# A change to a kernel

A Trainium2 kernel in raw Bass. Each change is traced through the code before it is run; then its result is given, and at the end why.

## The inputs

From the reference program:

~~~python
D_MODEL = 1024
BATCH = 1
SEQ = 256
DEPTH = 1
CHUNK = 64
N_META = 16
Q_BLOCK = 128
N_PAD = Q_BLOCK - N_META
PREFIX = N_PAD + N_META
MIX_WIDTH = D_MODEL
RET_HEADS = 4
RET_DV = (MIX_WIDTH // 2) // RET_HEADS
RET_DK = RET_DV // 2
FOX_HEADS = 8
FOX_DH = (MIX_WIDTH // 2) // FOX_HEADS
D_FF = 2816
CONV_W = 3
ROPE_BASE = 10000.0
EPS = 1e-6
NEG = -1e30
RET_QK = RET_HEADS * RET_DK
RET_V = RET_HEADS * RET_DV
FOX_W = FOX_HEADS * FOX_DH
SPLIT_POINTS = (RET_QK, 2 * RET_QK, 2 * RET_QK + RET_V, 2 * RET_QK + 2 * RET_V,
                2 * RET_QK + 2 * RET_V + FOX_W, 2 * RET_QK + 2 * RET_V + 2 * FOX_W,
                2 * RET_QK + 2 * RET_V + 3 * FOX_W)
IN_WIDTH = 2 * RET_QK + 2 * RET_V + 3 * FOX_W + FOX_HEADS
DEPTH_2 = 2
SB_HEADS = 8
SB_HEAD_DIM = 64
SB_WIDTH = SB_HEADS * SB_HEAD_DIM
CONV_CH = D_MODEL // 2
CONV_K = 31
NORM_EPS = 1e-6
LN_EPS = 1e-5
IN_SIZES = [SB_WIDTH, SB_WIDTH, SB_WIDTH, CONV_CH, CONV_CH, D_MODEL, D_MODEL]
def setup_inputs(seed=0):
    out = dict(first_inputs(seed))
    for name, value in second_inputs(seed + 1).items():
        if name != "x":
            out[name + "_2"] = value
    return out
def setup_inputs(seed=0):
    import zlib
    import numpy as np
    out = dict(_drawn_inputs(seed))
    spreads = {}
    factors = {'ret_norm_g': 5.411,
     'ffn_norm_g': 3.419,
     'conv_b': 5.02,
     'conv_b_2': 3.576,
     'conv_ln_b_2': 6.626}
    for name, (base, spread) in spreads.items():
        noise = np.random.default_rng([zlib.crc32(name.encode()), seed]).standard_normal(out[name].shape)
        drawn = base * np.exp(spread * noise) if base else spread * noise
        out[name] = __import__('jax').numpy.asarray(drawn.astype(out[name].dtype))
    for name, factor in factors.items():
        out[name] = (out[name] * factor).astype(out[name].dtype)
    return out
~~~

## The kernel

This version passes the check below. Parts that the changes do not touch are left out, as marked.

~~~python
from contextlib import ExitStack
import numpy as np
import concourse.bass as bass
from concourse import mybir
F32 = mybir.dt.float32
F32R = mybir.dt.float32r
ALU = mybir.AluOpType
ACT = mybir.ActivationFunctionType
P = 128
D = 1024
DC = D // P
SEQ, META = 256, 16
T = META + SEQ
FF = 2816
FC = FF // P
LAYERS = 2
RET_H, RET_DK, RET_DV, CHUNK = 4, 64, 128, 64
FOX_H, FOX_DH = 8, 64
SB_H, SB_DH = 8, 64
CONV_W, CONV_K = 3, 31
CC = 4
T_A, T_B = META - CONV_W + 1, META
PAD = 112
EPS, LN_EPS, NEG = 1e-6, 1e-5, -1e30
S8 = DC * P
HALF = FC // 2
S11 = HALF * P
BLK = [(0, 128), (128, 256), (256, 272)]
SB_AT = [0, 272, 416]
SBW = 432
FOX_AT = [0, 128, 384]
FOXW = 656
FOX_BLK = [(128, 0, 128), (128, 128, 256), (16, 384, 272)]
RET_FROM = [0, 80, 208]
RET_AT = [0, 272, 464]
RETW = 528
G_QKV1, G_WO1, G_UP1, G_DN1 = 0, 6, 8, 19
G_LAYER = 23
L_UPA, L_DNA, L_MIX, L_AC, L_WO, L_UPB, L_DNB = 0, 11, 15, 24, 26, 28, 39
PER_LAYER = 43
N_UP, N_DN, N_WO, N_QKV1, N_MIX, N_AC = 11, 4, 2, 6, 9, 2
# ... lines 42 to 46 left out
PRM_G = 0
PRM_RETG = 80
# ... lines 49 to 52 left out
PRM_LNG = PRM_CB2 + LAYERS * CC
PRM_LNB = PRM_LNG + LAYERS * CC
PRM_N = PRM_LNB + LAYERS * CC
# ... lines 56 to 77 left out
SC_N = max(SC1_N, SC2_N, o)
G_GLU, G_V, G_QK = 8, 12, 20
SB_FROM = 14
LN_FROM = 27
# ... lines 82 to 95 left out
TAPS = tap_plan()
FOX_FROM = 7
RET_S, RET_T, RET_V = 18, 20, 21
WARM_UP = 6
FV, FQ, FK, RQ, RK, RV, RG = 0, 4, 5, 12, 14, 16, 20
ROTQ, ROTK, RET_O, RET_VAR = 0, 2, 12, 4
VV, QQ, GSB, GCV = 0, 4, 8, 16
def build(nc, hT, meta2, w8, w11, wff, fbias, prm_d, cst1_d, cst_d, outT):
    ctx = ExitStack()
    with ctx:
        def sb(name, shape, dt=F32):
            return ctx.enter_context(nc.sbuf_tensor(name, shape, dt))
        def sem(name):
            return ctx.enter_context(nc.semaphore(name))
        raw = sb("raw", [P, 4, S11])
        whi = sb("whi", [P, 4, S11], F32R)
        wlo = sb("wlo", [P, 4, S11], F32R)
        h = sb("h", [P, DC, T])
        xh = sb("xh", [P, DC, T], F32R)
        xl = sb("xl", [P, DC, T], F32R)
        ah = sb("ah", [P, FC, T], F32R)
        al = sb("al", [P, FC, T], F32R)
        proj = sb("proj", [P, 24, T])
        vT = sb("vT", [P, 3, 512])
        scr = sb("scr", [P, SC_N])
        prm = sb("prm", [P, PRM_N])
        cst = sb("cst", [P, 3 * P + SBW])
        m2 = sb("m2", [P, DC, META])
        acc = sb("acc", [P, T])
        sq = sb("sq", [P, 2, T])
        rinv = sb("rinv", [P, T])
        warm = sb("warm", [P, 2])
        ones = cst[:, 0:P]
        ident = cst[:, P:2 * P]
        trige = cst[:, 2 * P:3 * P]
        unseen = cst[:, 3 * P:3 * P + SBW]
        def s1(name):
            a, n = SC1[name]
            return scr[:, a:a + n]
        def s2(name):
            a, n = SC2[name]
            return scr[:, a:a + n]
# ... lines 138 to 152 left out
        W = [ctx.enter_context(nc.psum_tensor(f"W{i}", [P, 512], F32)) for i in range(4)]
        X = [ctx.enter_context(nc.psum_tensor(f"X{i}", [P, 512], F32)) for i in range(4)]
# ... lines 155 to 183 left out
        v2_mm, v2_ready = sem("v2_mm"), sem("v2_ready")
# ... lines 185 to 194 left out
        def split_base(p):
            return 8 * p if isinstance(p, int) and p <= 2 else 8 * p - 8
        POOL_ALL, SHARED = (0, 1, 2, 3), (0, 2)
        def ahead(j, own, nxt):
            return (0, 3, *own) if j == 0 else (1, j - 1, *nxt)
        K8A, K8S, K11 = (S8, POOL_ALL), (S8, SHARED), (S11, SHARED)
        @block.sync
        def _(sp):
            def load(g, src, j, cols, first=False):
                if not first:
                    sp.wait_ge(hi_ready[j], g)
                    sp.wait_ge(lo_ready[j], g)
                sp.dma_start(raw[:, j, 0:cols], src).then_inc(raw_landed[j], 16)
            def slab8(n):
                return w8[bass.ds(n, 1), :, :].rearrange("a p c -> p (a c)")
            def slab11(n):
                return w11[bass.ds(n, 1), :, :].rearrange("a p c -> p (a c)")
            def loads(n, g, slab, first_slab, cols):
                with sp.Fori(0, n) as i:
                    for j in range(4):
                        load(g + i, slab(first_slab + 4 * i + j), j, cols)
# ... lines 216 to 246 left out
        def _(pool):
            def lo(g, j, cols):
                pool.wait_ge(hi_ready[j], g + 1)
                pool.tensor_tensor(wlo[:, j, 0:cols], raw[:, j, 0:cols], whi[:, j, 0:cols].bitcast(F32),
                                   ALU.subtract).then_inc(lo_ready[j], 1)
            def los(n, g, kind):
                cols, slots = kind
                with pool.Fori(0, n) as i:
                    for j in slots:
                        lo(g + i, j, cols)
# ... lines 257 to 262 left out
            with pool.Fori(0, LAYERS) as l:
                g = G_LAYER + PER_LAYER * l
                los(N_UP, g + L_UPA, K8S)
                los(N_DN, g + L_DNA, K11)
                los(N_MIX, g + L_MIX, K8A)
                los(N_AC, g + L_AC, K8A)
                los(N_WO, g + L_WO, K8S)
                los(N_UP, g + L_UPB, K8S)
                los(N_DN, g + L_DNB, K11)
        @block.scalar
        def _(act):
            def hi(g, j, cols, first=False):
                act.wait_ge(raw_landed[j], 16 * g + 16)
                if not first:
                    act.wait_ge(mm_done, 4 * g + j - 3)
                act.activation(whi[:, j, 0:cols], raw[:, j, 0:cols], ACT.Copy).then_inc(hi_ready[j], 1)
            def hi_ahead(g, j, own, nxt):
                dg, slot, cols, _ = ahead(j, own, nxt)
                hi(g + dg, slot, cols, first=isinstance(g, int) and g + dg == 0)
            def warm_up(func):
                act.activation(warm[:, 1:2], warm[:, 0:1], func)
            def sqrt_stat(p, t=0):
                act.wait_ge(var_ready, p + 1)
                act.activation(rinv[:, t:], rinv[:, t:], ACT.Sqrt).then_inc(sqrt_ready, 1)
            def split_x(p, m, t=0):
                act.activation(xh[:, bass.ds(m, 1), t:], h[:, bass.ds(m, 1), t:], ACT.Copy,
                               scale=prm[:, bass.ds(PRM_G + 8 * p + m, 1)]).then_inc(xh_ready, 1)
            def square(p, m, b, t=0):
                act.activation(sq[:, b, t:], h[:, bass.ds(m, 1), t:], ACT.Square).then_inc(sq_ready, 1)
            def ffn_up(g, f, own, nxt, conv=False):
                t = T_B if conv else 0
                def group(i, own, nxt):
                    for j in range(4):
                        b, c = j // 2, 2 * i + j // 2
                        hi_ahead(g + i, j, own, nxt)
                        if j % 2 == 0:
                            if conv:
                                act.wait_ge(conv_ready, c + 1)
                            else:
                                act.wait_ge(evac_done, 4 * (g + i) + j + 1)
                            act.activation(actv[:, b, t:], gate[:, b, 2 + t:T + 2], ACT.Silu).then_inc(act_ready, 1)
                        else:
                            act.wait_ge(prod_ready, FC * f + c + 1)
                            act.activation(ah[:, bass.ds(c, 1), t:], prod[:, b, t:], ACT.Copy).then_inc(ah_ready, 1)
                warm_up(ACT.Silu)
                with act.Fori(0, N_UP - 1) as i:
                    group(i, own, own)
                group(N_UP - 1, own, nxt)
            def residual_tail(p, m, b, n, t):
                act.wait_ge(acc_done, 8 * p + m - 1)
                act.wait_ge(evac_done, n)
                square(p, m, b, t)
                if not (isinstance(p, int) and p == 2):
                    split_x(p, m, t)
            def ffn_down(g, p, nxt, t=0):
                def group(i, nxt):
                    for j in range(4):
                        hi_ahead(g + i, j, K11, nxt)
                        if j % 2:
                            residual_tail(p, 2 * i + j // 2, j // 2, 4 * (g + i) + j + 1, t)
                act.preload_act_table_set("sqrt_and_others")
                with act.Fori(0, N_DN - 1) as i:
                    group(i, K11)
                group(N_DN - 1, nxt)
            def out_proj(g, p, own=K8S, t=0, rounded=0):
                act.preload_act_table_set("sqrt_and_others")
                for i in range(N_WO):
                    for j in range(4):
                        if 4 * i + j >= rounded:
                            hi_ahead(g + i, j, own, own if i < N_WO - 1 else K8S)
                        residual_tail(p, 4 * i + j, j % 2, 4 * (g + i) + j + 1, t)
# ... lines 334 to 344 left out
            def fox_exp(hd):
                act.wait_ge(fl_max, hd + 1)
                for b in range(3):
                    r, at, w = FOX_BLK[b]
                    act.activation(prob[0:r, hd % 2, at:at + w], prob[0:r, hd % 2, at:at + w], ACT.Exp,
                                   bias=nmx[0:r, hd % 2, b:b + 1],
                                   accum_out=rsum[0:r, hd % 2, b:b + 1]).then_inc(fl_exp, 1)
            def fox_probT(hd):
                act.wait_ge(ft_mm, hd + 1)
                if hd >= 1:
                    act.wait_ge(fo_mm, hd)
                act.activation(probT[:, 0:416], X[2][:, 0:416], ACT.Copy).then_inc(ft_ready, 1)
                act.activation(probT[0:16, 416:SBW], X[2][0:16, 416:SBW], ACT.Copy).then_inc(ft_ready, 1)
            def fox_hi(c):
                act.wait_ge(fo_mm, 2 * c + 2)
                act.activation(ah[:, CC + c, :], X[3][:, 0:T], ACT.Copy).then_inc(fo_hi, 1)
            def ret_decay(hd):
                if hd >= 2:
                    act.wait_ge(ro_mm, hd - 1)
                elif hd == 1:
                    act.wait_ge(rot_ready, 4)
                else:
                    act.wait_ge(c1_landed, 16)
                act.activation(decay[:, hd % 2, :], dist, ACT.Exp,
                               scale=float(np.log1p(-2.0 ** (-5.0 - hd)))).then_inc(rd_ready, 1)
            def ret_square(hd):
                act.wait_ge(ro_mm, hd + 1)
                act.activation(proj[:, RET_O + hd, :], X[2][:, 0:T], ACT.Copy).then_inc(ro_copy, 1)
                if hd >= 2:
                    act.wait_ge(rv_mm, hd - 1)
                act.activation(sq[:, hd % 2, :], X[2][:, 0:T], ACT.Square).then_inc(ro_sq, 1)
            def ret_sqrt(hd):
                act.wait_ge(rvar_ready, hd + 1)
                act.activation(proj[:, RET_VAR + hd, :], proj[:, RET_VAR + hd, :], ACT.Sqrt).then_inc(rsqrt_ready, 1)
            for s in range(4 * N_QKV1):
# ... lines 380 to 397 left out
                if s > RET_V:
                    ret_square(s - RET_V - 1)
                    ret_decay(s - RET_V + 1)
            hi_ahead(G_WO1, 0, K8A, K8A)
            act.preload_act_table_set("sqrt_and_others")
            ret_sqrt(0)
            ret_square(2)
            ret_square(3)
            for hd in range(1, RET_H):
                ret_sqrt(hd)
            act.wait_ge(evac_done, 4 * N_QKV1)
            act.activation(proj[:, RG:RG + 4, :], proj[:, RG:RG + 4, :], ACT.Silu).then_inc(rg_ready, 1)
            for hd in range(RET_H):
                act.wait_ge(ro_ready, hd + 1)
                act.activation(ah[:, hd, :], proj[:, RET_O + hd, :], ACT.Copy).then_inc(ro_hi, 1)
            out_proj(G_WO1, 1, K8A, T_A, rounded=1)
            sqrt_stat(1, T_A)
            ffn_up(G_UP1, 0, K8S, K11, conv=True)
            ffn_down(G_DN1, 2, K8S, T_B)
            sqrt_stat(2, T_B)
            for m in range(DC):
                act.wait_ge(trans_done, m + 2)
                split_x(3, m)
            for m in range(DC):
                act.wait_ge(acc_done, 8 * 3 + m - 1)
                square(3, m, m % 2)
            def mixer(g, l, p):
                def soften(hd):
                    n = 3 * (SB_H * l + hd)
                    act.wait_ge(z_mm, SB_H * l + hd + 1)
                    if hd:
                        act.wait_ge(keep_ready, SB_H * l + hd)
                    act.activation(soft, X[hd % 2][:, 0:SBW], ACT.Abs).then_inc(soft_step, 1)
                    act.wait_ge(soft_step, n + 1)
                    act.activation(soft, soft, ACT.Exp, scale=-1.0).then_inc(soft_step, 1)
                    act.wait_ge(soft_step, n + 2)
                    act.activation(soft, soft, ACT.Ln, bias=1.0).then_inc(soft_step, 1)
                def weights(hd):
                    act.wait_ge(arg_ready, SB_H * l + hd + 1)
                    act.activation(attn, attn, ACT.Exp).then_inc(attn_ready, 1)
                def out_hi(c):
                    act.wait_ge(o_mm, SB_H * l + 2 * c + 2)
                    act.activation(ah[:, c, :], X[2][:, 0:T], ACT.Copy).then_inc(o_hi, 1)
                for s in range(4 * N_MIX):
# ... lines 442 to 452 left out
                    if s == LN_FROM + 6:
                        act.wait_ge(ln_var, l + 1)
                        act.activation(acc[:, :], acc[:, :], ACT.Sqrt).then_inc(ln_sqrt, 1)
                        act.preload_act_table_set("silu_and_others")
                    if s == LN_FROM + 8:
                        for c in range(CC):
                            act.wait_ge(ln_norm, CC * l + c + 1)
                            act.activation(y[:, c, :], y[:, c, :], ACT.Silu, scale=prm[:, bass.ds(PRM_LNG + CC * l + c, 1)],
                                           bias=prm[:, bass.ds(PRM_LNB + CC * l + c, 1)]).then_inc(ln_silu, 1)
                        for c in range(CC):
                            act.wait_ge(ln_silu, CC * l + c + 1)
                            act.activation(ah[:, CC + c, :], y[:, c, :], ACT.Copy).then_inc(s_hi, 1)
                    hi_ahead(g + s // 4, s % 4, K8A, K8A)
                    if s < G_GLU and s % 2:
                        c = s // 2
                        act.wait_ge(evac_done, 4 * g + s + 1)
                        act.activation(proj[:, 4 + c, :], proj[:, 4 + c, :], ACT.Sigmoid).then_inc(glu_sig, 1)
                    if s == G_GLU:
                        act.preload_act_table_set("natural_log_exp_and_others")
                ga = g + N_MIX
                hi_ahead(ga, 0, K8A, K8A)
                act.wait_ge(evac_done, 4 * ga - DC)
                act.activation(proj[:, GSB:GSB + DC, :], proj[:, GSB:GSB + DC, :], ACT.Sigmoid).then_inc(sig_ready, 1)
                hi_ahead(ga, 1, K8A, K8A)
                act.wait_ge(evac_done, 4 * ga)
                act.activation(proj[:, GCV:GCV + DC, :], proj[:, GCV:GCV + DC, :], ACT.Sigmoid).then_inc(sig_ready, 1)
                hi_ahead(ga, 2, K8A, K8A)
                hi_ahead(ga, 3, K8A, K8A)
                for j in range(4):
                    hi_ahead(ga + 1, j, K8A, K8S)
                    for m in (2 * j, 2 * j + 1):
                        act.wait_ge(mix_ready, DC * l + m + 1)
                        act.activation(ah[:, DC + m, :], proj[:, GSB + m, :], ACT.Copy).then_inc(mix_hi, 1)
                out_proj(ga + N_AC, p)
            with act.Fori(0, LAYERS) as l:
                g, p = G_LAYER + PER_LAYER * l, 4 + 3 * l
                sqrt_stat(p - 1)
                ffn_up(g + L_UPA, 1 + 2 * l, K8S, K11)
                ffn_down(g + L_DNA, p, K8A)
                sqrt_stat(p)
                mixer(g + L_MIX, l, p + 1)
                sqrt_stat(p + 1)
                ffn_up(g + L_UPB, 2 + 2 * l, K8S, K11)
                ffn_down(g + L_DNB, p + 2, K8S)
            sqrt_stat(3 + 3 * LAYERS)
        @block.vector
        def _(dve):
            def lo_ahead(g, j, own, nxt):
                dg, slot, cols, pools = ahead(j, own, nxt)
                if slot not in pools:
                    dve.wait_ge(hi_ready[slot], g + dg + 1)
                    dve.tensor_tensor(wlo[:, slot, 0:cols], raw[:, slot, 0:cols], whi[:, slot, 0:cols].bitcast(F32),
                                      ALU.subtract).then_inc(lo_ready[slot], 1)
            def norm_factor(p, t=0):
                dve.wait_ge(stat_mm, p + 1)
                dve.tensor_scalar(rinv[:, t:], X[3][:, t:T], 1.0 / D, EPS, ALU.mult, ALU.add).then_inc(var_ready, 1)
                dve.wait_ge(sqrt_ready, p + 1)
                dve.reciprocal(rinv[:, t:], rinv[:, t:]).then_inc(r_ready, 1)
            def scaled(out, bank, n, t=0):
                dve.wait_ge(mm_done, n)
                return dve.tensor_tensor(out, W[bank][:, t:T], rinv[:, t:], ALU.mult)
            def take_lo(p, m, t=0):
                dve.wait_ge(xh_ready, split_base(p) + m + 1)
                dve.scalar_tensor_tensor(xl[:, bass.ds(m, 1), t:], h[:, bass.ds(m, 1), t:],
                                         prm[:, bass.ds(PRM_G + 8 * p + m, 1)],
                                         xh[:, bass.ds(m, 1), t:].bitcast(F32), ALU.mult, ALU.subtract).then_inc(xl_ready, 1)
            def add_square(p, m, b, t=0, first=False):
                dve.wait_ge(sq_ready, 8 * p + m + 1)
                dve.wait_ge(acc_zero, p + 1)
                if not first:
                    dve.wait_ge(acc_done, 8 * p + m)
                dve.tensor_tensor(acc[:, t:], acc[:, t:], sq[:, b, t:], ALU.add).then_inc(acc_done, 1)
            def residual(p, m, b, bank, n, slabs, coef, t):
                dve.wait_ge(mm_done, n)
                dve.scalar_tensor_tensor(h[:, bass.ds(m, 1), t:], W[bank][:, t:T], coef, h[:, bass.ds(m, 1), t:],
                                         ALU.mult, ALU.add).then_inc(evac_done, slabs)
                dve.wait_ge(evac_done, n)
                add_square(p, m, b, t)
                if not (isinstance(p, int) and p == 2):
                    take_lo(p, m, t)
            def clear_sum():
                dve.memset(acc[:, :], 0.0).then_inc(acc_zero, 1)
            def ffn_up(g, f, p, own, nxt, conv=False):
                ta, tb = (T_A, T_B) if conv else (0, 0)
                def group(i, own, nxt):
                    for j in range(4):
                        b, c = j // 2, 2 * i + j // 2
                        n = 4 * (g + i) + j + 1
                        if j == 0:
                            dve.wait_ge(r_ready, p + 1)
                        if j % 2 == 0:
                            scaled(gate[:, b, 2 + ta:T + 2], j, n, ta).then_inc(evac_done, 1)
                        if j % 2 == 0 and conv:
                            dve.wait_ge(evac_done, n)
                            w = [prm[:, bass.ds(PRM_CW1 + CONV_W * c + k, 1)] for k in range(CONV_W)]
                            dve.tensor_scalar(actv[:, b, tb:], gate[:, b, tb:T], w[0], prm[:, bass.ds(PRM_CB1 + c, 1)],
                                              ALU.mult, ALU.add).then_inc(cv_step, 1)
                            dve.wait_ge(cv_step, 2 * c + 1)
                            dve.scalar_tensor_tensor(actv[:, b, tb:], gate[:, b, tb + 1:T + 1], w[1], actv[:, b, tb:],
                                                     ALU.mult, ALU.add).then_inc(cv_step, 1)
                            dve.wait_ge(cv_step, 2 * c + 2)
                            dve.scalar_tensor_tensor(gate[:, b, tb + 2:T + 2], gate[:, b, tb + 2:T + 2], w[2],
                                                     actv[:, b, tb:], ALU.mult, ALU.add).then_inc(conv_ready, 1)
                        if j % 2:
                            scaled(upv[:, tb:], j, n, tb).then_inc(evac_done, 1)
                            dve.wait_ge(evac_done, n)
                            dve.wait_ge(act_ready, FC * f + c + 1)
                            dve.tensor_tensor(prod[:, b, tb:], actv[:, b, tb:], upv[:, tb:], ALU.mult).then_inc(prod_ready, 1)
                        lo_ahead(g + i, j, own, nxt)
                        if j >= 2:
                            cc = 2 * i + j - 2
                            dve.wait_ge(ah_ready, FC * f + cc + 1)
                            dve.tensor_tensor(al[:, bass.ds(cc, 1), tb:], prod[:, j - 2, tb:],
                                              ah[:, bass.ds(cc, 1), tb:].bitcast(F32), ALU.subtract).then_inc(al_ready, 1)
                with dve.Fori(0, N_UP - 1) as i:
                    group(i, own, own)
                group(N_UP - 1, own, nxt)
            def ffn_down(g, p, nxt, coef, t=0):
                def group(i, nxt):
                    for j in range(4):
                        lo_ahead(g + i, j, K11, nxt)
                        if j % 2:
                            residual(p, 2 * i + j // 2, j // 2, j - 1, 4 * (g + i) + j + 1, 2, coef, t)
                clear_sum()
                with dve.Fori(0, N_DN - 1) as i:
                    group(i, K11)
                group(N_DN - 1, nxt)
            def out_proj(g, p, own=K8S, t=0):
                clear_sum()
                for i in range(N_WO):
                    for j in range(4):
                        lo_ahead(g + i, j, own, own if i < N_WO - 1 else K8S)
                        residual(p, 4 * i + j, j % 2, j, 4 * (g + i) + j + 1, 1, 1.0, t)
            dve.memset(warm[:, :], 0.0)
            dve.memset(vT[:, 0, :], 0.0).then_inc(warm_set, 1)
            clear_sum()
            dve.memset(s1("mx"), 0.0).then_inc(zero_set, 1)
            dve.memset(s1("rsum"), 1.0).then_inc(zero_set, 1)
            dve.wait_ge(hi_ready[0], 1)
            dve.tensor_tensor(wlo[:, 0, 0:S8], raw[:, 0, 0:S8], whi[:, 0, 0:S8].bitcast(F32),
                              ALU.subtract).then_inc(lo_ready[0], 1)
            dve.wait_ge(prm_landed, 16)
            for m in range(DC):
# ... lines 596 to 603 left out
            def rows(b):
                return BLK[b][1] - BLK[b][0]
            def forget_gates():
                dve.wait_ge(ff_mm, 1)
                dve.tensor_tensor(ff_s, X[2][0:FOX_H, 0:T], rinv[0:FOX_H, :], ALU.mult).then_inc(ff_step, 1)
                dve.wait_ge(ff_step, 1)
                dve.tensor_scalar(ff_s, ff_s, fb_s, None, ALU.add).then_inc(ff_step, 1)
                dve.wait_ge(ff_step, 2)
                dve.scalar_tensor_tensor(fe_s, ff_s, -1.0, ff_s, ALU.mult, ALU.max).then_inc(ff_abs, 1)
            def forget_logs():
                dve.wait_ge(ff_log, 2)
                dve.scalar_tensor_tensor(ff_s, ff_s, 0.0, fe_s, ALU.min, ALU.subtract).then_inc(ff_step, 1)
            def forget_tokens():
                dve.wait_ge(lt_mm, 1)
                for b in range(3):
                    dve.tensor_scalar(lf_s[0:rows(b), FOX_H * b:FOX_H * b + FOX_H], X[2][0:rows(b), FOX_H * b:FOX_H * b + FOX_H],
                                      -1.0 / FOX_DH ** -0.5, None, ALU.mult).then_inc(lf_ready, 1)
# ... lines 621 to 633 left out
            def fox_probs(hd):
                dve.wait_ge(fl_exp, 3 * hd + 3)
                dve.reciprocal(rsinv[:, hd % 2, 0:3], rsum[:, hd % 2, 0:3]).then_inc(fp_step, 1)
                dve.wait_ge(fp_step, hd + 1)
                for b in range(3):
                    r, at, w = FOX_BLK[b]
                    dve.tensor_scalar(prob[0:r, hd % 2, at:at + w], prob[0:r, hd % 2, at:at + w],
                                      rsinv[0:r, hd % 2, b:b + 1], None, ALU.mult).then_inc(fp_ready, 1)
            def fox_lo(c):
                dve.wait_ge(fo_hi, c + 1)
                dve.tensor_tensor(al[:, CC + c, :], X[3][:, 0:T], ah[:, CC + c, :].bitcast(F32),
                                  ALU.subtract).then_inc(fo_lo, 1)
            def values_on_tokens(k, b, bank):
                dve.wait_ge(vt_mm, k + 1)
                dve.tensor_copy(vT[0:rows(b), b, :], X[bank][0:rows(b), :]).then_inc(vt_ready, 1)
            def rotary(k, src, dst):
                x1, x2 = proj[:, src, :], proj[:, src + 1, :]
                t1, t2 = decay[:, 1, 0:T], sq[:, 0, :]
                n = 4 * k
                for a, b, op, out in ((cos, sin, ALU.subtract, dst), (sin, cos, ALU.add, dst + 1)):
                    if n:
                        dve.wait_ge(rot_ready, n // 2)
                    dve.tensor_tensor(t1, x1, a, ALU.mult).then_inc(rot_step, 1)
                    dve.tensor_tensor(t2, x2, b, ALU.mult).then_inc(rot_step, 1)
                    n += 2
                    dve.wait_ge(rot_step, n)
                    dve.tensor_tensor(proj[:, out, :], t1, t2, op).then_inc(rot_ready, 1)
            def ret_weights(hd):
                dve.wait_ge(rs_mm, hd + 1)
                dve.wait_ge(rd_ready, hd + 1)
                for b in range(3):
                    r, w, at = rows(b), T - RET_FROM[b], RET_AT[b]
                    src = X[0][0:r, 0:w] if b == 0 else X[1][0:r, at - RET_AT[1]:at - RET_AT[1] + w]
                    dve.scalar_tensor_tensor(decay[0:r, hd % 2, at:at + w], src, RET_DK ** -0.5,
                                             decay[0:r, hd % 2, at:at + w], ALU.mult, ALU.mult).then_inc(rs_ready, 1)
            def ret_var(hd):
                dve.wait_ge(rv_mm, hd + 1)
                dve.tensor_scalar(proj[:, RET_VAR + hd, :], X[3][:, 0:T], 1.0 / RET_DV, EPS, ALU.mult,
                                  ALU.add).then_inc(rvar_ready, 1)
            def ret_norm(hd):
                dve.wait_ge(rsqrt_ready, hd + 1)
                dve.reciprocal(proj[:, RET_VAR + hd, :], proj[:, RET_VAR + hd, :]).then_inc(rn_step, 1)
                dve.wait_ge(rn_step, 2 * hd + 1)
                dve.scalar_tensor_tensor(proj[:, RET_O + hd, :], proj[:, RET_O + hd, :], prm[:, PRM_RETG + hd:PRM_RETG + hd + 1],
                                         proj[:, RET_VAR + hd, :], ALU.mult, ALU.mult).then_inc(rn_step, 1)
# ... lines 679 to 726 left out
            for hd in range(RET_H):
                dve.wait_ge(rn_step, 2 * hd + 2)
                dve.tensor_tensor(proj[:, RET_O + hd, :], proj[:, RET_O + hd, :], proj[:, RG + hd, :],
                                  ALU.mult).then_inc(ro_ready, 1)
            for hd in range(RET_H):
                dve.wait_ge(ro_hi, hd + 1)
                dve.tensor_tensor(al[:, hd, :], proj[:, RET_O + hd, :], ah[:, hd, :].bitcast(F32),
                                  ALU.subtract).then_inc(ro_lo, 1)
            out_proj(G_WO1, 1, K8A, T_A)
            norm_factor(1, T_A)
            ffn_up(G_UP1, 0, 1, K8S, K11, conv=True)
            ffn_down(G_DN1, 2, K8S, 1.0, T_B)
            dve.wait_ge(m2_landed, 16)
            dve.tensor_copy(h[:, :, 0:META], m2[:, :, :]).then_inc(trans_done, 1)
            norm_factor(2, T_B)
            clear_sum()
            dve.wait_ge(r_ready, 3)
            for m in range(DC + 1):
                if m < DC:
# ... lines 746 to 755 left out
            def mixer(g, l, p):
                def taps(s):
                    for c, k, own, before in TAPS[s]:
                        w = prm[:, bass.ds(PRM_CW2 + CC * CONV_K * l + CONV_K * c + k, 1)]
                        if k == 0:
                            dve.wait_ge(u_ready, CC * l + c + 1)
                            dve.tensor_scalar(y[:, c, :], u[:, c, 0:T], w, prm[:, bass.ds(PRM_CB2 + CC * l + c, 1)],
                                              ALU.mult, ALU.add).then_inc(conv_step, 1)
                        else:
                            dve.wait_ge(conv_step, CC * CONV_K * l + before + 1)
                            dve.scalar_tensor_tensor(y[:, c, :], u[:, c, k:k + T], w, y[:, c, :], ALU.mult,
                                                     ALU.add).then_inc(conv_step, 1)
                def keeps(hd):
                    n = SB_H * l + hd
                    dve.wait_ge(soft_step, 3 * n + 3)
                    if hd:
                        dve.wait_ge(cum_mm, n)
                    dve.scalar_tensor_tensor(keep, X[hd % 2][:, 0:SBW], 0.0, soft, ALU.max, ALU.add).then_inc(sp_step, 1)
                    dve.wait_ge(sp_step, n + 1)
                    dve.scalar_tensor_tensor(keep, unseen, 1.0, keep, ALU.subtract, ALU.mult).then_inc(keep_ready, 1)
                def arguments(hd):
                    n = SB_H * l + hd
                    dve.wait_ge(cum_mm, n + 1)
                    if hd:
                        dve.wait_ge(o_mm, n)
                    dve.scalar_tensor_tensor(attn, unseen, NEG, X[hd % 2][:, 0:SBW], ALU.mult, ALU.add).then_inc(arg_ready, 1)
                def out_lo(c):
                    dve.wait_ge(o_hi, CC * l + c + 1)
                    dve.tensor_tensor(al[:, c, :], X[2][:, 0:T], ah[:, c, :].bitcast(F32), ALU.subtract).then_inc(o_lo, 1)
                ga = g + N_MIX
                for s in range(4 * N_MIX):
# ... lines 787 to 819 left out
                    if s < G_GLU:
                        c = s // 2
                        scaled(proj[:, 4 + c if s % 2 else c, :], j, n).then_inc(evac_done, 1)
                        if s % 2:
                            dve.wait_ge(glu_sig, CC * l + c + 1)
# ... lines 825 to 836 left out
                    if G_V + 1 < s <= G_V + 4:
                        b = s - G_V - 2
                        dve.wait_ge(v2_mm, 3 * l + b + 1)
                        dve.tensor_copy(vT[0:rows(b), b, :], X[1 + b][0:rows(b), :]).then_inc(v2_ready, 1)
                    taps(s)
                    if not late and hd >= 3 and hd % 2:
                        out_lo((hd - 3) // 2)
                def attn_gate(j):
                    for m in (2 * j, 2 * j + 1):
                        dve.wait_ge(mm_done, 4 * ga + j + 1)
                        dve.wait_ge(sig_ready, 2 * l + 1)
                        ins = dve.tensor_tensor(proj[:, GSB + m, :], W[m % 4][:, 0:T], proj[:, GSB + m, :], ALU.mult)
                    ins.then_inc(evac_done, 1)
# ... lines 850 to 864 left out
                        dve.tensor_tensor(proj[:, GSB + m, :], proj[:, GSB + m, :], proj[:, GCV + m, :],
                                          ALU.add).then_inc(mix_ready, 1)
                    for m in (2 * j, 2 * j + 1):
                        dve.wait_ge(mix_hi, DC * l + m + 1)
                        dve.tensor_tensor(al[:, DC + m, :], proj[:, GSB + m, :], ah[:, DC + m, :].bitcast(F32),
                                          ALU.subtract).then_inc(mix_lo, 1)
                out_proj(ga + N_AC, p)
            with dve.Fori(0, LAYERS) as l:
                g, p = G_LAYER + PER_LAYER * l, 4 + 3 * l
                norm_factor(p - 1)
                ffn_up(g + L_UPA, 1 + 2 * l, p - 1, K8S, K11)
                ffn_down(g + L_DNA, p, K8A, 0.5)
                norm_factor(p)
                dve.wait_ge(r_ready, p + 1)
                mixer(g + L_MIX, l, p + 1)
                norm_factor(p + 1)
                ffn_up(g + L_UPB, 2 + 2 * l, p + 1, K8S, K11)
                ffn_down(g + L_DNB, p + 2, K8S, 0.5)
            norm_factor(3 + 3 * LAYERS)
            dve.wait_ge(r_ready, 4 + 3 * LAYERS)
            for m in range(DC):
                dve.scalar_tensor_tensor(h[:, m, META:T], h[:, m, META:T], prm[:, PRM_G + 72 + m:PRM_G + 73 + m],
                                         rinv[:, META:T], ALU.mult, ALU.mult).then_inc(out_ready, 1)
        @block.tensor
        def _(pe):
            def emptied(n):
                if not (isinstance(n, int) and n <= 0):
                    pe.wait_ge(evac_done, n)
            def slab(g, j, rhs, out, at=0, start=True, stop=True, each=None):
                pe.wait_ge(lo_ready[j], g + 1)
                for k, (mh, ml) in enumerate(rhs):
                    if each is not None and k >= each[2]:
                        pe.wait_ge(each[0], each[1] + k - each[2] + 1)
                    w = slice((at + k) * P, (at + k + 1) * P)
                    pe.matmul(out, whi[:, j, w], mh, start=start and k == 0, stop=False, skip_group_check=True)
                    pe.matmul(out, whi[:, j, w], ml, start=False, stop=False, skip_group_check=True)
                    ins = pe.matmul(out, wlo[:, j, w], mh, start=False, stop=stop and k == len(rhs) - 1,
                                    skip_group_check=True)
                return ins
            def x_rhs(t=0):
                return [(xh[:, k, t:], xl[:, k, t:]) for k in range(DC)]
            def a_rhs(t=0):
                return [(ah[:, k, t:], al[:, k, t:]) for k in range(FC)]
            X_RHS, A_RHS = x_rhs(), a_rhs()
            def stat(p, t=0):
                pe.wait_ge(acc_done, 8 * p + 8)
                pe.matmul(X[3][:, t:T], ones, acc[:, t:], start=True, stop=True, skip_group_check=True).then_inc(stat_mm, 1)
            def project(g, j, rhs, each=None, behind=3, t=0):
                emptied(4 * g + j - behind)
                slab(g, j, rhs, W[j][:, t:T], each=each).then_inc(mm_done, 1)
            def first_pair(g, rhss, each, behind=(3, 3), t=(0, 0)):
# ... lines 916 to 918 left out
                for k in range(DC):
                    pe.wait_ge(each[0], each[1] + k + 1)
                    w = slice(k * P, k * P + P)
                    for j in range(2):
# ... lines 923 to 927 left out
                        if k == DC - 1:
                            ins.then_inc(mm_done, 1)
            def ffn_up(g, p, ta=0, tb=0):
                first_pair(g, (x_rhs(ta), x_rhs(tb)), (xl_ready, split_base(p)), t=(ta, tb))
                stat(p, ta)
                for j in range(2, 4):
                    t = tb if j % 2 else ta
                    project(g, j, x_rhs(t), t=t)
                with pe.Fori(1, N_UP) as i:
                    for j in range(4):
                        t = tb if j % 2 else ta
                        project(g + i, j, x_rhs(t), t=t)
            def ffn_down(g, f, t=0):
                def group(i, first=False):
                    for j in range(4):
                        half = j % 2
                        if half == 0:
                            emptied(4 * (g + i) + j - 3)
                        slab(g + i, j, a_rhs(t)[half * HALF:(half + 1) * HALF], W[j - half][:, t:T], start=half == 0,
                             stop=half == 1, each=(al_ready, FC * f + half * HALF, 0) if first and j < 2 else None).then_inc(mm_done, 1)
                group(0, first=True)
                with pe.Fori(1, N_DN) as i:
                    group(i)
            def out_proj(g, rhs, ready, behind=(3, 3, 3, 3)):
                first_pair(g, (rhs, rhs), ready, behind)
                for n in range(2, 4 * N_WO):
                    project(g + n // 4, n % 4, rhs, behind=behind[n] if n < 4 else 3)
            def mm(out, lhsT, rhs, start):
                return pe.matmul(out, lhsT, rhs, start=start, stop=True, skip_group_check=True)
            def turn(out, c, src, b):
                a, e = BLK[b]
                if b < 2:
                    return pe.transpose(out[:, P * c:P * c + P], src[:, a:e], ident)
                return mm(out[0:16, P * c:P * c + P], src[:, a:e], ident, c == 0)
            def forget_logits():
                pe.wait_ge(wffg_ready, DC)
                for k in range(DC):
                    pe.wait_ge(h_landed[k // 2], 16)
                    ins = mm(X[2][0:FOX_H, 0:T], wffg[:, k, :], h[:, k, :], k == 0)
                ins.then_inc(ff_mm, 1)
            def forget_turn():
                pe.wait_ge(ff_step, 3)
                for b, (a, e) in enumerate(BLK):
                    ins = mm(X[2][0:e - a, FOX_H * b:FOX_H * b + FOX_H], ff_s[:, a:e], ident[0:FOX_H, 0:FOX_H], b == 0)
                ins.then_inc(lt_mm, 1)
            def forget_sums():
                pe.wait_ge(lf_ready, 3)
                pe.wait_ge(c1_landed, 16)
                for b, (a, e) in enumerate(BLK):
                    ins = mm(X[2][0:FOX_H, a:T], lf_s[0:e - a, FOX_H * b:FOX_H * b + FOX_H], later[0:e - a, 0:T - a], b == 0)
                ins.then_inc(c_mm, 1)
# ... lines 979 to 987 left out
                def bias(out, b, m):
                    return mm(out, ident[0:FOX_H, hd:hd + 1].to_broadcast([FOX_H, m]), csum[:, 0:BLK[b][1]], False)
# ... lines 990 to 995 left out
            def fox_turn(hd):
                pe.wait_ge(fp_ready, 3 * hd + 3)
                if hd:
                    pe.wait_ge(ft_ready, 2 * hd)
                pb = prob[:, hd % 2, :]
                pe.transpose(X[2][:, 0:128], pb[:, 0:128], ident)
                pe.transpose(X[2][:, 128:256], pb[:, 128:256], ident)
                pe.transpose(X[2][:, 256:272], pb[0:16, 384:512], ident[0:16, 0:16])
                pe.transpose(X[2][:, 272:400], pb[:, 256:384], ident)
                pe.transpose(X[2][:, 400:416], pb[0:16, 512:640], ident[0:16, 0:16])
                mm(X[2][0:16, 416:432], pb[0:16, 640:656], ident[0:16, 0:16], True).then_inc(ft_mm, 1)
            def fox_values(hd):
                c, p0 = hd // 2, 64 * (hd % 2)
                pe.wait_ge(ft_ready, 2 * hd + 2)
                if c and not p0:
                    pe.wait_ge(fo_lo, c)
                for b in range(3):
                    r = BLK[b][1] - BLK[b][0]
                    ins = mm(X[3][p0:p0 + 64, BLK[b][0]:T], vT[0:r, b, 64 * hd:64 * hd + 64],
                             probT[0:r, SB_AT[b]:SB_AT[b] + T - BLK[b][0]], b == 0)
                ins.then_inc(fo_mm, 1)
# ... lines 1017 to 1033 left out
            def ret_values(hd):
                pe.wait_ge(rs_ready, 3 * hd + 3)
                if hd == 0:
                    pe.wait_ge(vt_ready, 6)
                else:
                    pe.wait_ge(ro_sq, hd)
                for b in range(3):
                    r = BLK[b][1] - BLK[b][0]
                    ins = mm(X[2][:, RET_FROM[b]:T], vT[0:r, b, P * hd:P * hd + P],
                             decay[0:r, hd % 2, RET_AT[b]:RET_AT[b] + T - RET_FROM[b]], b == 0)
                ins.then_inc(ro_mm, 1)
            def ret_sums(hd):
                pe.wait_ge(ro_sq, hd + 1)
                if hd:
                    pe.wait_ge(rvar_ready, hd)
                mm(X[3][:, 0:T], ones, sq[:, hd % 2, :], True).then_inc(rv_mm, 1)
            pe.wait_ge(warm_set, 1)
            for _ in range(WARM_UP):
# ... lines 1052 to 1096 left out
            for j in range(4):
                emptied(4 * G_WO1 + j - 3)
                slab(G_WO1, j, fox, W[j][:, T_A:T], stop=False)
            for j in range(4):
                slab(G_WO1, j, ret, W[j][:, T_A:T], at=CC, start=False,
                     each=(ro_lo, 0, 0) if j == 0 else None).then_inc(mm_done, 1)
            for j in range(4):
                project(G_WO1 + 1, j, fox + ret, t=T_A)
            ffn_up(G_UP1, 1, T_A, T_B)
            ffn_down(G_DN1, 0, T_B)
            stat(2, T_B)
            def mixer(g, l):
                def scores(hd):
                    c, p0, bank = hd // 2, 64 * (hd % 2), hd % 2
                    pe.wait_ge(evac_done, 4 * g + G_V + 2 * c + 2)
                    if hd == 1:
                        pe.wait_ge(v2_ready, 3 * l + 3)
                    elif hd >= 2:
                        pe.wait_ge(arg_ready, SB_H * l + hd - 1)
                    for b in range(3):
                        a, w = P * b, T - P * b
                        ins = mm(X[bank][:, SB_AT[b]:SB_AT[b] + w], kpad[p0:p0 + 64, c, a:a + P],
                                 proj[p0:p0 + 64, QQ + c, a:T], b == 0)
                    ins.then_inc(z_mm, 1)
                def sums(hd):
                    bank = hd % 2
                    pe.wait_ge(keep_ready, SB_H * l + hd + 1)
                    for b in range(3):
                        for jb in range(b, 3):
                            r = BLK[jb][1] - BLK[jb][0]
                            w = T - P * jb
                            ins = mm(X[bank][:, SB_AT[b] + P * (jb - b):SB_AT[b] + P * (jb - b) + w],
                                     (trige if jb == b else ones)[0:r, :], keep[0:r, SB_AT[jb]:SB_AT[jb] + w], False)
                    ins.then_inc(cum_mm, 1)
                def values(hd):
                    c, p0 = hd // 2, 64 * (hd % 2)
                    pe.wait_ge(attn_ready, SB_H * l + hd + 1)
                    if hd == 0:
                        pe.wait_ge(v2_ready, 3 * l + 3)
                    elif p0 == 0:
                        pe.wait_ge(o_lo, CC * l + c)
                    for b in range(3):
                        r = BLK[b][1] - BLK[b][0]
                        ins = mm(X[2][p0:p0 + 64, P * b:T], vT[0:r, b, 64 * hd:64 * hd + 64],
                                 attn[0:r, SB_AT[b]:SB_AT[b] + T - P * b], b == 0)
                    ins.then_inc(o_mm, 1)
                def channel_sums(k):
                    pe.wait_ge(ln_sum, 2 * l + k)
                    mm(X[3][:, 0:T], ones, acc[:, :], True).then_inc(ln_mm, 1)
                def branch(ga, j, rhs):
                    emptied(4 * ga + j - 1)
                    for half in range(2):
                        ins = slab(ga, j, rhs, W[(2 * j + half) % 4][:, 0:T], at=CC * half)
                    ins.then_inc(mm_done, 1)
# ... lines 1151 to 1187 left out
def tiles(w, cols):
    k = w.shape[0] // P
    return w[:, cols].reshape(k, P, P).transpose(1, 0, 2).reshape(P, k * P)
def chunk_cols(start, n):
    return [np.arange(start + P * c, start + P * c + P) for c in range(n)]
def interleaved(a, b):
    return [x for pair in zip(a, b) for x in pair]
def half_heads(start):
    head = np.arange(RET_H)[:, None] * RET_DK + np.arange(RET_DK // 2)[None, :]
    return [start + head.reshape(-1), start + RET_DK // 2 + head.reshape(-1)]
def down_slabs(w):
    return [tiles(w[half * HALF * P:(half + 1) * HALF * P], c) for c in chunk_cols(0, DC) for half in range(2)]
def branch_slabs(w):
    cols = chunk_cols(0, DC)
    return [np.concatenate([tiles(w, cols[2 * j]), tiles(w, cols[2 * j + 1])], 1) for j in range(4)]
def chunked(v):
    return np.asarray(v).reshape(-1, P).T
def constants():
# ... lines 1206 to 1226 left out
    ang = np.tile(ang, (RET_H, 1)).astype(np.float32)
    first = np.concatenate([later, mask, dist, np.cos(ang), np.sin(ang)], 1)
    return first.astype(np.float32), every.astype(np.float32)
def kernel(**inputs):
# ... lines 1231 to 1263 left out
    first, every = constants()
# ... lines 1265 to 1277 left out
    args = [nc.dram_tensor("in_" + k, v.shape, mybir.dt.from_np(v.dtype), kind="ExternalInput").ap()
            for k, v in arrays.items()]
    out = nc.dram_tensor("out_0", (P, DC, SEQ), F32, kind="ExternalOutput").ap()
# ... lines 1281 to 1285 left out
~~~

## The check

Each version is built for the chip and then run in the instruction-level simulator with its race detector on. The run must end, and the outputs must be finite and agree with the reference within bounds. A version can fail by a data race, a semaphore race, a deadlock, NaN or inf, wrong values, a read of memory that it has not written, or a refusal by the build. The simulator fills memory that was never written with NaN and refuses most reads of bytes that still belong to an earlier tile.

## Change 1, to the kernel above

~~~diff
--- before.py
+++ after.py
@@ -534,11 +534,11 @@
                 dve.memset(acc[:, :], 0.0).then_inc(acc_zero, 1)
             def ffn_up(g, f, p, own, nxt, conv=False):
                 ta, tb = (T_A, T_B) if conv else (0, 0)
-                def group(i, own, nxt):
+                def group(i, own, nxt, first=False):
                     for j in range(4):
                         b, c = j // 2, 2 * i + j // 2
                         n = 4 * (g + i) + j + 1
-                        if j == 0:
+                        if first and j == 0:
                             dve.wait_ge(r_ready, p + 1)
                         if j % 2 == 0:
                             scaled(gate[:, b, 2 + ta:T + 2], j, n, ta).then_inc(evac_done, 1)
@@ -558,13 +558,17 @@
                             dve.wait_ge(evac_done, n)
                             dve.wait_ge(act_ready, FC * f + c + 1)
                             dve.tensor_tensor(prod[:, b, tb:], actv[:, b, tb:], upv[:, tb:], ALU.mult).then_inc(prod_ready, 1)
-                        lo_ahead(g + i, j, own, nxt)
+                        if not (first and j == 0):
+                            lo_ahead(g + i, j, own, nxt)
                         if j >= 2:
                             cc = 2 * i + j - 2
                             dve.wait_ge(ah_ready, FC * f + cc + 1)
                             dve.tensor_tensor(al[:, bass.ds(cc, 1), tb:], prod[:, j - 2, tb:],
                                               ah[:, bass.ds(cc, 1), tb:].bitcast(F32), ALU.subtract).then_inc(al_ready, 1)
-                with dve.Fori(0, N_UP - 1) as i:
+                lo_ahead(g, 0, own, own)
+                norm_factor(p, ta)
+                group(0, own, own, first=True)
+                with dve.Fori(1, N_UP - 1) as i:
                     group(i, own, own)
                 group(N_UP - 1, own, nxt)
             def ffn_down(g, p, nxt, coef, t=0):
@@ -733,7 +737,6 @@
                 dve.tensor_tensor(al[:, hd, :], proj[:, RET_O + hd, :], ah[:, hd, :].bitcast(F32),
                                   ALU.subtract).then_inc(ro_lo, 1)
             out_proj(G_WO1, 1, K8A, T_A)
-            norm_factor(1, T_A)
             ffn_up(G_UP1, 0, 1, K8S, K11, conv=True)
             ffn_down(G_DN1, 2, K8S, 1.0, T_B)
             dve.wait_ge(m2_landed, 16)
@@ -871,13 +874,11 @@
                 out_proj(ga + N_AC, p)
             with dve.Fori(0, LAYERS) as l:
                 g, p = G_LAYER + PER_LAYER * l, 4 + 3 * l
-                norm_factor(p - 1)
                 ffn_up(g + L_UPA, 1 + 2 * l, p - 1, K8S, K11)
                 ffn_down(g + L_DNA, p, K8A, 0.5)
                 norm_factor(p)
                 dve.wait_ge(r_ready, p + 1)
                 mixer(g + L_MIX, l, p + 1)
-                norm_factor(p + 1)
                 ffn_up(g + L_UPB, 2 + 2 * l, p + 1, K8S, K11)
                 ffn_down(g + L_DNB, p + 2, K8S, 0.5)
             norm_factor(3 + 3 * LAYERS)
@@ -1110,7 +1111,7 @@
                     c, p0, bank = hd // 2, 64 * (hd % 2), hd % 2
                     pe.wait_ge(evac_done, 4 * g + G_V + 2 * c + 2)
                     if hd == 1:
-                        pe.wait_ge(v2_ready, 3 * l + 3)
+                        pe.wait_ge(v2_ready, 3 * l + 1)
                     elif hd >= 2:
                         pe.wait_ge(arg_ready, SB_H * l + hd - 1)
                     for b in range(3):
~~~

### Trace

1. The hunks, in order.
 - Hunk 1 (vector `ffn_up`): `group` gains `first=False`. The wait on `r_ready` for `p + 1` now runs only when `first and j == 0`.
 - Hunk 2 (vector `ffn_up`): `lo_ahead(g + i, j, ...)` is skipped for `first and j == 0`. Before the groups come `lo_ahead(g, 0, own, own)`, `norm_factor(p, ta)` and a peeled `group(0, ..., first=True)`. The loop runs 1 to `N_UP - 1`. Touched: `raw`, `whi`, `wlo` slot 3, `hi_ready[3]`, `lo_ready[3]`, `rinv`, `X[3]`, `stat_mm`, `var_ready`, `sqrt_ready`, `r_ready`.
 - Hunk 3: `norm_factor(1, T_A)` before the conv `ffn_up` goes.
 - Hunk 4: `norm_factor(p - 1)` and `norm_factor(p + 1)` in the layer loop go.
 - Hunk 5 (tensor, `scores`): for `hd == 1` the wait on `v2_ready` falls from `3 * l + 3` to `3 * l + 1`. Touched: bank `X[1]`.

2. Hunk 1, the wait. `r_ready` is incremented once per `norm_factor`, by the reciprocal on the same engine. The peeled group waits for `p + 1` before its first `scaled` read of `rinv`. Groups 1 to 10 come later on the same queue and `rinv` is not rewritten until the next `norm_factor`. The Trainium skill says VectorE is strict FIFO but that same-engine read-after-write needs a semaphore; the one wait at group 0 supplies it, and once passed it holds for all later groups. Closed by `if first and j == 0: dve.wait_ge(r_ready, p + 1)`.

3. Hunk 2, trip count. The `i` values were 0..9 in the loop plus 10 peeled at the end. They are now 0 peeled, 1..9 in the loop, and 10 peeled. Eleven groups remain. `c = 2 * i + j // 2` with `i = 0` gives 0 and 1, as before, and `cc` gives 0 and 1. The count closes.

4. Hunk 2, what the moved `lo_ahead` does. `ahead(0, own, nxt)` returns `(0, 3, *own)`, so `dg = 0` and slot = 3. `own` is `K8S = (S8, SHARED)`, with pools (0, 2). Slot 3 is not in it, so the vector engine runs `dve.wait_ge(hi_ready[3], g + 1)` and then the subtract into `wlo[:, 3, 0:1024]`. One increment of `lo_ready[3]` results, as before; the skip in the peeled group avoids a second. Count of increments: unchanged.

5. Does the moved wait still get its producer? At the first call `g = G_UP1 = 8`, so the wait is `hi_ready[3] >= 9`. `hi_ready` is incremented by `hi` on the scalar engine. The scalar `out_proj(G_WO1, 1, K8A, T_A, rounded=1)` with g = 6 runs these, through `hi_ahead`:
 - i = 0, j = 0 is skipped; its (gen 6, slot 3) came from `hi_ahead(G_WO1, 0, K8A, K8A)` earlier.
 - i = 0, j = 1, 2, 3: gen 7, slots 0, 1, 2.
 - i = 1, j = 0: gen 7, slot 3.
 - i = 1, j = 1, 2, 3: gen 8, slots 0, 1, 2.
 
 So at its end slot 3 has generations 0 to 7, which is a count of 8. Generation 8 of slot 3 is still missing.

6. Where is generation 8 of slot 3 made? In the scalar `ffn_up`, group 0, `j = 0`: `hi_ahead(g + i, j, own, nxt)` gives `hi(8, 3, S8)`. The printed scalar order is:
 `out_proj(G_WO1, 1, K8A, T_A, rounded=1)`
 `sqrt_stat(1, T_A)`
 `ffn_up(G_UP1, 0, K8S, K11, conv=True)`
 The diff does not touch these lines. `sqrt_stat(1, T_A)` begins with `act.wait_ge(var_ready, p + 1)`, that is `var_ready >= 2`, and the scalar engine's one stream cannot pass it.

7. Who raises `var_ready` to 2? Only `norm_factor`: `dve.tensor_scalar(rinv[:, t:], X[3][:, t:T], ...).then_inc(var_ready, 1)`. Call p = 0 (its place is left out) supplies count 1. The call for p = 1 now sits inside the vector `ffn_up`, after `lo_ahead(g, 0, own, own)`. The vector stream is at `wait_ge(hi_ready[3], 9)` and has not reached it.

8. The cycle, then:
 - vector: waits for `hi_ready[3] >= 9`, before `norm_factor(1)`;
 - scalar: waits for `var_ready >= 2`, before `hi(8, 3)`.
 
 Each increment stands behind the other engine's wait. Could another engine break it? Tensor produces `stat_mm` and `mm_done`, gpsimd `lo_ready` and sync `raw_landed`; none increments `hi_ready` or `var_ready` in printed code. Could count 9 already have been met by an extra early `hi` in left-out lines? The counts used by the load gate, `sp.wait_ge(hi_ready[j], g)`, and by the subtract, `hi_ready[slot], g + dg + 1`, make each generation worth exactly one, and slot 3's raw for generation 8 cannot have been rounded twice. No escape is found.

9. Was the old order free of this? Before, `norm_factor(1, T_A)` came first: it raised `var_ready`, the scalar engine ran the Sqrt and then group 0's `hi(8, 3)`, and the vector engine met `lo_ahead` later, after `scaled` of `j = 0`. The move inverted the vector side only. The scalar side was not given the matching move of its `hi_ahead` ahead of `sqrt_stat`.

10. The layer loop repeats it: scalar `sqrt_stat(p - 1)` precedes `ffn_up(g + L_UPA, ...)`, and `sqrt_stat(p + 1)` precedes `ffn_up(g + L_UPB, ...)`. These are never reached.

11. Hunks 3 and 4: are the statistics otherwise the same? The calls become `norm_factor(1, T_A)` since `ta = T_A` for conv, and `norm_factor(p - 1, 0)` and `norm_factor(p + 1, 0)`. The arguments match the removed ones. No further fault.

12. Hunk 5: is `X[1]` drained when `scores(1)` writes it? The copies run b = 0, 1, 2 from `X[1 + b]`, each with `.then_inc(v2_ready, 1)`. With l = 0 the wait is now for 1, reached by the b = 0 copy, which reads `X[1]`. With l = 1 it is 4, again b = 0, since the first layer gave 3. Only the vector engine increments it, in FIFO order. `scores(1)` writes only `X[hd % 2]` = `X[1]`. Bank `X[2]` is next written by `values(0)`, which keeps `pe.wait_ge(v2_ready, 3 * l + 3)`, and that wait also covers the reads of `vT`. The placement of these calls within the tensor engine's `mixer` is left out. The relaxed wait closes on the b = 0 copy.

13. Weighing. The relaxed `v2_ready` wait looks sound. The moved `lo_ahead` makes a two-engine cycle between `hi_ready[3]` and `var_ready` that no timing avoids, met at the first feed-forward block, before any output is stored. The forecast is that the run stops there with the vector and scalar engines waiting on each other.

Verdict before the run: it deadlocks (chance of passing: 3 in 100).

### Result

The version deadlocked.

~~~text
DeadlockException: Deadlock detected!
simulate(): machine quiescent with 48 timeline(s) still parked — deadlock:
  core 0 I-1159: parked on SemWait { wait: SyncWait { sync_type: semaphore, id: 120, ant_name: Some("var_ready"), wait_mode: sem_ge_imm, wait_value: Some(2), wait_reg: None }, receive_overhead_ns: 8 }
  core 0 I-197: parked on SemWait { wait: SyncWait { sync_type: semaphore, id: 107, ant_name: Some("hi_ready3"), wait_mode: sem_ge_reg, wait_value: None, wait_reg: Some("SP_tmp_165") }, receive_overhead_ns: 0 }
  core 0 I-3124: parked on SemWait { wait: SyncWait { sync_type: semaphore, id: 107, ant_name: Some("hi_ready3"), wait_mode: sem_ge_imm, wait_value: Some(9), wait_reg: None }, receive_overhead_ns: 7 }
  core 0 I-706: parked on SemWait { wait: SyncWait { sync_type: semaphore, id: 104, ant_name: Some("hi_ready0"), wait_mode: sem_ge_reg, wait_value: None, wait_reg: Some("Pool_tmp_703") }, receive_overhead_ns: 35 }
[cut]
~~~

## Trying a fix

Steps 5 to 8 found it. I-1159's `var_ready` 2 is the scalar wait, and I-3124's `hi_ready3` 9 the vector wait; the message is cut. The repair must supply the move named in step 9, also before both layer blocks of step 10, so the early subtract stays.

~~~diff
--- before.py
+++ after.py
@@ -292,8 +292,9 @@
             def ffn_up(g, f, own, nxt, conv=False):
                 t = T_B if conv else 0
-                def group(i, own, nxt):
+                def group(i, own, nxt, first=False):
                     for j in range(4):
                         b, c = j // 2, 2 * i + j // 2
-                        hi_ahead(g + i, j, own, nxt)
+                        if not (first and j == 0):
+                            hi_ahead(g + i, j, own, nxt)
                         if j % 2 == 0:
                             if conv:
@@ -306,5 +307,6 @@
                             act.activation(ah[:, bass.ds(c, 1), t:], prod[:, b, t:], ACT.Copy).then_inc(ah_ready, 1)
                 warm_up(ACT.Silu)
-                with act.Fori(0, N_UP - 1) as i:
+                group(0, own, own, first=True)
+                with act.Fori(1, N_UP - 1) as i:
                     group(i, own, own)
                 group(N_UP - 1, own, nxt)
@@ -412,4 +414,5 @@
                 act.activation(ah[:, hd, :], proj[:, RET_O + hd, :], ACT.Copy).then_inc(ro_hi, 1)
             out_proj(G_WO1, 1, K8A, T_A, rounded=1)
+            hi_ahead(G_UP1, 0, K8S, K8S)
             sqrt_stat(1, T_A)
             ffn_up(G_UP1, 0, K8S, K11, conv=True)
@@ -487,4 +490,5 @@
             with act.Fori(0, LAYERS) as l:
                 g, p = G_LAYER + PER_LAYER * l, 4 + 3 * l
+                hi_ahead(g + L_UPA, 0, K8S, K8S)
                 sqrt_stat(p - 1)
                 ffn_up(g + L_UPA, 1 + 2 * l, K8S, K11)
@@ -492,4 +496,5 @@
                 sqrt_stat(p)
                 mixer(g + L_MIX, l, p + 1)
+                hi_ahead(g + L_UPB, 0, K8S, K8S)
                 sqrt_stat(p + 1)
                 ffn_up(g + L_UPB, 2 + 2 * l, K8S, K11)
~~~

The rounding of slot 3 now waits only for its load and for `mm_done` at `4 * g`, which the preceding block supplies without the new statistic. The vector subtract can then finish and reach `norm_factor`. The peeled scalar group skips that one rounding, so each generation still counts once and eleven groups remain. The risks are a left-out load gate and the relaxed `v2_ready` wait, a possible second fault; both look sound, so a pass is likely. Chance of passing: 90 in 100.

The patched version passed the check.

The run confirms that the cycle is gone with the early subtract, the peeled groups and the relaxed `v2_ready` wait all kept. It proves no hunk alone, and the patched version was not run on a chip. The patch cures the fault. It gives up no freedom that change 1 had kept: `sqrt_stat` now stands behind slot 3's `raw_landed` and `mm_done` waits at the three feed-forward call sites that it precedes, but the early subtract had already put `norm_factor`, and so `var_ready`, behind that rounding. The waits inside `load` are printed; its calls for these slabs are on left-out lines.

## Why change 1 failed

The rule comes from the code: each engine's stream is in order, so a vector stream that awaits the slab before it gives the statistic cannot meet a scalar stream that awaits the statistic before it makes the slab. Before the change, `norm_factor` stood ahead of `lo_ahead` on the vector side. A chip would hang too: the Trainium skill's hang guide names an unsatisfiable set of semaphore waits as a cause of hangs (not run).

The trace in hindsight. The forecast of a deadlock was right, and steps 5 to 8 decided it. Step 5's count of 8 for slot 3, step 7's first call and step 8's answer to an early ninth `hi` leaned on left-out lines; the parked waits show only that `hi_ready[3]` was still below 9 and `var_ready` below 2, which is what the cycle needs. The failing run stopped before the relaxed `v2_ready` wait of step 12, but the patched version keeps that wait and passed, which bears the step out for this check. The step did not follow bank `X[3]`, which the b = 2 copy reads, to its next writer, and where `scores` and `channel_sums` are called is not printed. Step 10's repeats in the layer loop were never reached in the failing run; the patched version has no such order there.

To carry over. When a wait for another engine's product is moved ahead of a step whose result that engine awaits, check that engine's program order for the same pair: if it still awaits the result before making the product, both stop.
